# A change to a kernel

A Trainium2 kernel in raw Bass. Each change is traced through the code before it is run; then its result is given, and at the end why.

## The inputs

From the reference program:

~~~python
D_MODEL = 1024
BATCH = 1
SEQ = 1024
DEPTH = 1
N_Q_HEADS = 8
N_KV_HEADS = 2
HEAD_DIM = 64
Q_GROUP = N_Q_HEADS // N_KV_HEADS
ATTN_WIDTH = N_Q_HEADS * HEAD_DIM
KV_WIDTH = N_KV_HEADS * HEAD_DIM
WINDOW = 128
BLOCK = 128
N_BUCKETS = 32
MAX_DISTANCE = 128
NEG_INF = -1e30
SSM_WIDTH = D_MODEL // 2
SSM_GROUP = 16
SSM_GROUPS = SSM_WIDTH // SSM_GROUP
SSM_STATE = 64
DT_MIN = 1e-3
DT_MAX = 1e-1
N_BRANCHES = 2
D_FF = 4 * D_MODEL
IN_WIDTH = ATTN_WIDTH + 2 * KV_WIDTH + SSM_WIDTH + N_BRANCHES * D_MODEL
SPLITS = (ATTN_WIDTH, ATTN_WIDTH + KV_WIDTH, ATTN_WIDTH + 2 * KV_WIDTH,
          ATTN_WIDTH + 2 * KV_WIDTH + SSM_WIDTH, ATTN_WIDTH + 2 * KV_WIDTH + SSM_WIDTH + D_MODEL)
RMS_EPS = 1e-6
CHUNK = 128
A_GROUPS = 8
A_WIDTH = 512
A_HEAD = A_WIDTH // A_GROUPS
B_WIDTH = 512
CONV_WIDTH = 3
C_WIDTH = 512
POOL_WINDOWS = (2, 4, 8, 16)
C_GROUP = C_WIDTH // len(POOL_WINDOWS)
IN_TOTAL = 3 * A_WIDTH + 4 * B_WIDTH + 2 * C_WIDTH + 3 * D_MODEL
LN_EPS = 1e-5
def setup_inputs(seed=0):
    out = dict(first_inputs(seed))
    for name, value in second_inputs(seed + 1).items():
        if name != "x":
            out[name + "_2"] = value
    return out
def setup_inputs(seed=0):
    import zlib
    import numpy as np
    out = dict(_drawn_inputs(seed))
    spreads = {}
    factors = {'sinks': 6.553, 'lam_re': 8.0}
    for name, (base, spread) in spreads.items():
        noise = np.random.default_rng([zlib.crc32(name.encode()), seed]).standard_normal(out[name].shape)
        drawn = base * np.exp(spread * noise) if base else spread * noise
        out[name] = __import__('jax').numpy.asarray(drawn.astype(out[name].dtype))
    for name, factor in factors.items():
        out[name] = (out[name] * factor).astype(out[name].dtype)
    return out
~~~

## The kernel

This version passes the check below. Parts that the changes do not touch are left out, as marked.

~~~python
import concourse.bass as bass
from concourse import mybir
from contextlib import ExitStack
import numpy as np
P = 128
SEQ, D = 1024, 1024
KD = D // P
MT = SEQ // P
HALF = SEQ // 2
HEADS, KV, HD = 8, 2, 64
BUCKETS, WINDOW, MAXD = 32, 128, 128
G, C, NS = 32, 16, 64
TAU = 8
CH = SEQ // TAU
# ... lines 15 to 41 left out
PANELS.insert(-1, ([("wo", 0), ("wo", 1)], 0))
PANELS += [([("wo", i)], 1) for i in (2, 3)]
# ... lines 44 to 52 left out
pair("au", 4)
# ... lines 54 to 69 left out
WHOLE = ("wo", "w2", "v2w", "w3")
# ... lines 71 to 73 left out
for _p, (_keys, _d) in enumerate(PANELS):
# ... lines 75 to 79 left out
    for _i, _key in enumerate(_keys):
# ... lines 81 to 85 left out
for _i in range(2):
    _order.remove(("wo", _i))
    _order.insert(_order.index(("sb", 5 + _i)) + 1, ("wo", _i))
UNIT = {key: n for n, key in enumerate(_order)}
LAST_OF = [max(UNIT[key] for key in keys) + 1 for keys, d in PANELS]
PANEL_AT = {keys[0]: p for p, (keys, d) in enumerate(PANELS)}
HOME = [p for p, (keys, d) in enumerate(PANELS) if not d]
PANEL_PAST = {p: _slots[n - 2] for n, p in enumerate(_slots) if n >= 2}
# ... lines 94 to 110 left out
FILLS += [(("wo", 0), "A0"), (("wo", 1), "A1")]
for _m in range(2, MT):
    FILLS += [(("wo", _m), "A%d" % (_m % 2)), (("t1", _m - 2), "X%d" % (_m % 2))]
# ... lines 114 to 119 left out
for _m in range(MT):
    FILLS += [(("fo", FCH - 1, n, _m), BANKS4[(2 * _m + n) % 4]) for n in range(2)]
    if _m >= 3 and _m < 7:
        FILLS.append((("t2", _m - 3), "A%d" % ((_m - 3) % 2)))
FILLS += [(("t2", m), "A%d" % (m % 2)) for m in range(4, 8)]
TAIL = [("au", t) for t in range(4)] + [("v2", m) for m in range(MT)] + [("ws", 0)] + [("az", t) for t in range(4)]
# ... lines 126 to 132 left out
FILLS += [(key, ("X0", "X1", "A0", "A1")[i % 4]) for i, key in enumerate(TAIL)]
DONE = {key: n + 1 for n, (key, buf) in enumerate(FILLS)}
# ... lines 135 to 141 left out
RSTD_ORDER = [("x", m) for m in range(MT)] + [(n, m) for m in range(MT) for n in ("wo", "x1")]
# ... lines 143 to 146 left out
RSTD = {key: n + 1 for n, key in enumerate(RSTD_ORDER)}
# ... lines 148 to 160 left out
def hybrid_kernel(nc, io, out):
# ... lines 162 to 165 left out
    with ctx:
        arena = ctx.enter_context(nc.sbuf_tensor("arena", [P, 207 * 256], f32))
        ORIGIN = nc.sbuf_base - 207 * KB
        def at(name, shape, kib, dt=f32):
            return nc.alloc_sbuf_tensor_at(name, shape, dt, offset=ORIGIN + int(kib * KB))
# ... lines 171 to 174 left out
        raw = at("raw", [P, 2, KD, 2 * P], 0)
        rawk = at("rawk", [P, 2, KW, W4], 0)
        WH, WL = at("WH", [P, 2, KD, P], 16, f32r), at("WL", [P, 2, KD, P], 24, f32r)
        vec = at("vec", [P, 512], 32)
        ident = at("ident", [P, P], 34)
        XH = [at("XH0", [P, KD, HALF], 36.5, f32r), at("XH1", [P, KD, HALF], 68.5, f32r)]
        XL = [at("XL0", [P, KD, HALF], 52.5, f32r), at("XL1", [P, KD, HALF], 84.5, f32r)]
        xtok = at("xtok", [P, MT, D], 100.5)
        pre1, xn_a, junk_a = at("pre1", [P, D], 132.5), at("xn_a", [P, 2, D], 136.5), at("junk_a", [P, D], 144.5)
        QH, QL = at("QH", [P, 4, SEQ], 100.5, f32r), at("QL", [P, 4, SEQ], 116.5, f32r)
        KH, KL = at("KH", [P, SEQ], 132.5, f32r), at("KL", [P, SEQ], 136.5, f32r)
        VH, VL = at("VH", [P, MT, P], 140.5, f32r), at("VL", [P, MT, P], 144.5, f32r)
        vtmp = at("vtmp", [P, SEQ], 156.5)
        ust = [at("ust0", [P, SEQ], 168.5), at("ust1", [P, SEQ], 160.5)]
# ... lines 189 to 191 left out
        AOH, AOL = at("AOH", [P, KW, SEQ], 100.5, f32r), at("AOL", [P, KW, SEQ], 116.5, f32r)
# ... lines 193 to 198 left out
        rt = at("rt", [P, 2, PAIRS * CH // 4], 174.5)
        BBr, BBi = at("BBr", [P, PAIRS, 2, C], 174.5), at("BBi", [P, PAIRS, 2, C], 176.5)
        RC, RS = at("RC", [P, PAIRS, CH], 178.5), at("RS", [P, PAIRS, CH], 186.5)
        Bbr, Bbi = at("Bbr", [P, PAIRS, C], 194.5), at("Bbi", [P, PAIRS, C], 195.5)
        Cr, nCi = at("Cr", [P, PAIRS, C], 196.5), at("nCi", [P, PAIRS, C], 197.5)
        lam = at("lam", [P, 24, PAIRS], 198.5)
        Ar, Ai = at("Ar", [P, TAU + 1, PAIRS], 200), at("Ai", [P, TAU + 1, PAIRS], 200.5625)
        dsk, eye16 = at("dsk", [32, PAIRS], 201.125), at("eye16", [32, C], 201.1875)
        kd = at("kd", [32, PAIRS, C], 201.25)
        FXr, FXi = at("FXr", [P, PAIRS, TAU + 1, C], 34.5), at("FXi", [P, PAIRS, TAU + 1, C], 43.5)
        M1r, M1i = at("M1r", [P, PAIRS, TAU, C], 52.5), at("M1i", [P, PAIRS, TAU, C], 60.5)
        ETr, ETi = at("ETr", [P, PAIRS, P], 52.5), at("ETi", [P, PAIRS, P], 60.5)
        Hr, Hi = at("Hr", [P, PAIRS, CH], 52.5), at("Hi", [P, PAIRS, CH], 60.5)
        U, Lm = at("U", [P, G, CH], 68.5), at("Lm", [P, G, P], 84.5)
        Vr, Vi = at("Vr", [P, PAIRS // 2, CH], 132.5), at("Vi", [P, PAIRS // 2, CH], 136.5)
        Ysb = at("Ysb", [P, 2, 8, CH], 140.5)
        Dk = [at("Dk0", [P, PAIRS // 2, CH], 148.5), at("Dk1", [P, PAIRS // 2, CH], 194.5)]
        gin = [at("gin0", [P, SEQ], 152.5), at("gin1", [P, SEQ], 202.5)]
        Kt = at("Kt", [32, PAIRS, P], 156.5)
        T0, T1 = at("T0", [P, PAIRS // 2, CH], 164.5), at("T1", [P, PAIRS // 2, CH], 168.5)
# ... lines 219 to 225 stand in the diff
        WOH = [at("WOH0", [P, KD, W4], 34.5, f32r), at("WOH1", [P, KD, W4], 66.5, f32r)]
        WOL = [at("WOL0", [P, KD, W4], 50.5, f32r), at("WOL1", [P, KD, W4], 82.5, f32r)]
        WOR = at("WOR", [P, KD, W4], 50.5)
        post1, pre2 = at("post1", [P, D], 178.5), at("pre2", [P, D], 182.5)
        xr1 = [at("xr1_%d" % i, [P, D], 186.5 + 4 * i) for i in range(3)]
        xn_b = [at("xn_b0", [P, D], 198.5), at("xn_b1", [P, D], 172.5)]
        junk_b = at("junk_b", [P, D], 202.5)
        F = at("F", [P, MT, D], 34.5)
        W2H, W2L = at("W2H", [P, 2, KW, W4], 66.5, f32r), at("W2L", [P, 2, KW, W4], 82.5, f32r)
        H = at("H", [P, 5, 2, SEQ], 164.5, f32r)
        HS = at("HS", [P, 5, 2, SEQ], 164.5)
        post2, pre3 = at("post2", [P, D], 180.5), at("pre3", [P, D], 184.5)
        xr2 = [at("xr2_%d" % m, [P, D], (116.5 + 4 * m if m < 4 else 148.5 if m == 4 else 34.5 + 4 * (m - 5)))
               for m in range(MT)]
        junk_c = at("junk_c", [P, W4], 98.5)
        V2WH, V2WL = at("V2WH", [P, KD, W4], 34.5, f32r), at("V2WL", [P, KD, W4], 50.5, f32r)
        V2, Y = at("V2", [P, MT, W4], 164.5), at("Y", [P, KW, SEQ], 180.5)
        wst, wsr = at("wst", [P, 8, P], 196.5), at("wsr", [P, 8, P], 66.5)
        lng, lnb = at("lng", [P, W4], 200.5), at("lnb", [P, W4], 202.5)
        bsb, cnt = at("bsb", [P, KW, P], 204.5), at("cnt", [P, KW, 16], 206.5)
        Ga, Sa = at("Ga", [P, 2, SEQ], 34.5), at("Sa", [P, 2, SEQ], 42.5)
        M = at("M", [P, KD, SEQ], 34.5)
        BH, BL = at("BH", [P, KW, SEQ], 66.5, f32r), at("BL", [P, KW, SEQ], 82.5, f32r)
        Gm = at("Gm", [P, 4, SEQ], 164.5)
        W3H, W3L = at("W3H", [P, KD, D], 100.5, f32r), at("W3L", [P, KD, D], 132.5, f32r)
        NH = [at("NH0", [P, KW, SEQ], 180.5, f32r), at("NH1", [P, KW, SEQ], 164.5, f32r)]
        NL = at("NL", [P, KD, SEQ], 34.5, f32r)
# ... lines 253 to 274 left out
        g_scr, m_scr = dram("g_scr", [16 * P, SEQ]), dram("m_scr", [KD * P, SEQ])
        x1_scr, x2_scr = dram("x1_scr", [SEQ, D]), dram("x2_scr", [SEQ, D])
        u_scr, y_scr = dram("u_scr", [P, G * CH]), dram("y_scr", [W4, SEQ])
# ... lines 278 to 287 left out
        xt_hi, rel_set = sem("xt_hi"), sem("rel_set")
# ... lines 289 to 301 left out
        z_act, zh_ready, zl_ready = sem("z_act"), sem("zh_ready"), sem("zl_ready")
        glu_mul, z2h, z2l = sem("glu_mul"), sem("z2_hi"), sem("z2_lo")
        merge_in, wo_in = [sem(f"merge{i}_loaded") for i in range(5)], sem("wo_loaded")
        m_sum, mh_ready, ml_ready = sem("m_sum"), sem("mh_ready"), sem("ml_ready")
# ... lines 306 to 326 left out
        def freed(eng, key):
            eng.wait_ge(evicted[BUF[key]], TURN[key] + 1)
# ... lines 329 to 332 left out
        def in_time(t):
            return t.rearrange("p (h t) -> p h t", t=TAU)
        def by_time(t):
            return t.rearrange("p (t h) -> p h t", t=TAU)
# ... lines 337 to 347 left out
        def _(sp):
# ... lines 349 to 356 left out
            def panel(key, src):
                s = panel_free(key)
                dst = rawk[:, s] if key[0] == "w2" else raw[:, s, 0:DEPTH_K.get(key[0], KD), :]
# ... lines 360 to 372 left out
            with nc.allow_non_contiguous_dma("small parameters"):
                for g2 in range(2):
                    dst = slice(g2 * NS, (g2 + 1) * NS)
                    for n, name in enumerate(("lam_re", "lam_im")):
# ... lines 377 to 386 left out
                for n, name in enumerate(("c_re", "c_im")):
# ... lines 388 to 457 left out
            def z_load(b):
                sp.wait_ge(y_out[b % 2], 16 * TAU * (b // 2 + 1))
                sp.dma_start(Z[:, b, :], y_scr[b * P:(b + 1) * P, :]).then_inc(z_in[b], 16)
# ... lines 461 to 471 left out
            z_load(3)
            panel(("gl", 2), wg[:, :, 256:512])
            gate_in(7)
            def merge_load(f):
                if f >= 5:
                    sp.wait_ge(ml_ready, f - 4)
                sp.dma_start(gs[f % 5][:], g_scr[(8 + f) * P:(9 + f) * P, :]).then_inc(merge_in[f % 5], 16)
                sp.dma_start(mi[f % 5][:], m_scr[f * P:(f + 1) * P, :]).then_inc(merge_in[f % 5], 16)
            sp.wait_ge(h_ready, 2)
            filled(sp, ("k", 1))
            sp.wait_ge(m_out[0], 64)
            sp.wait_ge(m_out[1], 64)
            wsb = io["w_ssm_branch"].rearrange("o (k p) n -> p (o k) n", p=P)
            wo1 = io["w_out"].rearrange("o (k p) n -> p (o k) n", p=P)
            panel(("sb", 0), wsb[:, :, 0:256])
            merge_load(0)
            merge_load(1)
            panel(("sb", 2), wsb[:, :, 256:512])
            merge_load(2)
            panel(("sb", 4), wsb[:, :, 512:768])
            sp.wait_ge(glu_mul, 4)
            merge_load(3)
            merge_load(4)
            filled(sp, ("gl", 3))
            assert state[0] == PANEL_AT["wo", 0]
            state[0] += 1
            sp.dma_start(WOR[:], wo1[:, :, 0:W4]).then_inc(wo_in, 16)
            panel(("sb", 6), wsb[:, :, 768:1024])
            for f in range(5, 8):
                merge_load(f)
            panel(("wo", 2), wo1[:, :, 512:768])
            sp.wait_ge(ml_ready, 5)
            sp.dma_start(post1[:], bass.AP(io["norm_mix_post"].tensor, 0, [[0, P], [1, D]])).then_inc(rows1_in, 16)
            sp.dma_start(pre2[:], bass.AP(io["norm_mlp_pre"].tensor, 0, [[0, P], [1, D]])).then_inc(rows1_in, 16)
            for m in range(2):
                sp.dma_start(xr1[m][:], xv[:, m, :]).then_inc(xr1_in[m], 16)
            for i in range(3, 4):
                panel(("wo", i), wo1[:, :, 256 * i:256 * (i + 1)])
            wf1 = io["w_ff_in"].rearrange("o (k p) n -> p (o k) n", p=P)
            wf2 = io["w_ff_out"].rearrange("o (k p) n -> p (o k) n", p=P)
            def fi_panel(t):
                panel(("fi", t), wf1[:, :, P * t:P * (t + 2)])
            def w2_panel(c, n):
                panel(("w2", 2 * c + n), wf2[:, KW * c:KW * (c + 1), W4 * n:W4 * (n + 1)])
            fi_panel(0)
            for m in range(2, MT):
                if m == 2:
                    sp.wait_ge(ml_ready, 8)
# ... lines 520 to 535 left out
            panel(("au", 0), w2[:, :, A_U:A_U + 256])
# ... lines 537 to 543 left out
            panel(("au", 2), w2[:, :, A_U + 256:A_U + 512])
            panel(("v2w", 0), w2[:, :, A_V:A_V + 256])
            for m in range(5, MT):
                filled(sp, ("t2", m - 5))
# ... lines 548 to 605 left out
        def _(act):
            state = [0]
            A = nc.scalar.activation
            def whole_home(key):
                n, i = key
                if n == "wo":
# ... lines 612 to 617 left out
            def hi(key):
# ... lines 619 to 625 left out
                if key in RING:
                    r, kb = RING[key], DEPTH_K.get(key[0], KD)
                    if r >= 2:
                        filled(act, RING_KEYS[r - 2])
                    A(unit_home(WH[:, r % 2, 0:kb, :], key), unit_of(raw[:, SLOT[p], 0:kb, :], key, i),
                      ACT.Copy).then_inc(w_hi, 1)
                else:
# ... lines 633 to 635 left out
                    A(whole_home(key), src, ACT.Copy).then_inc(w_hi, 1)
# ... lines 637 to 651 left out
            def xt_high(tag, m, dst):
                filled(act, (tag, m))
                A(dst, psum((tag, m)).rearrange("p (k t) -> p k t", k=KD), ACT.Copy).then_inc(xt_hi, 1)
# ... lines 655 to 670 left out
            def q_high(t):
                filled(act, ("q", t))
                A(QH[:, t, :], psum(("q", t)), ACT.Copy).then_inc(q_hi, 1)
# ... lines 674 to 680 left out
            A(brow[:], psum(("brow", 0))[0:HEADS, 0:ROWLEN], ACT.Copy).then_inc(evicted["X1"], 1)
# ... lines 682 to 692 left out
            A(KH[:], psum(("kv", 0)), ACT.Copy).then_inc(k_hi, 1)
# ... lines 694 to 698 left out
            A(vtmp[:], psum(("kv", 1)), ACT.Copy).then_inc(evicted["A1"], 1)
            def u_copy(t):
# ... lines 701 to 705 left out
                A(unperm(ust[t % 2][:]), perm(psum(("u", t))), ACT.Copy).then_inc(evicted[BUF["u", t]], 1)
# ... lines 707 to 709 left out
            A(VH[:], psum(("vt", 0)).rearrange("p (m n) -> p m n", m=MT), ACT.Copy).then_inc(v_hi, 1)
# ... lines 711 to 737 left out
            for u, (n, g) in enumerate(UNITS16):
# ... lines 739 to 746 left out
                A(PTH[:, half], psum(("pt", u)).rearrange("p (h j t) -> p h j t", h=2, j=4)[:, half], ACT.Copy
# ... lines 748 to 753 left out
                hp = slice(g * HD, (g + 1) * HD)
                A(AOH[hp, :, n * P:(n + 1) * P], psum(("o", u))[hp].rearrange("p (j t) -> p j t", j=4), ACT.Copy
                  ).then_inc(ao_hi, 1)
            for b in range(4):
                filled(act, ("et", b))
                A((ETr, ETi)[b // 2][:, (b % 2) * 8:(b % 2) * 8 + 8, :],
                  psum(("et", b)).rearrange("p (a t) -> p a t", a=8), ACT.Copy).then_inc(evicted[BUF["et", b]], 1)
            def attn_store(f):
                freed(act, ("at", f))
                act.dma_start(m_scr[f * P:(f + 1) * P, :], gin[f % 2][:]).then_inc(m_out[f % 2], 16)
            def kernel_copy(h):
                filled(act, ("k", h))
                A(Kt[:, 8 * h:8 * h + 8, :], psum(("k", h))[0:32, :].rearrange("p (a m) -> p a m", a=8), ACT.Copy
                  ).then_inc(evicted[BUF["k", h]], 1)
            def y_copy(b):
                filled(act, ("y", b))
                if b >= 2:
                    act.wait_ge(y_out[b % 2], 16 * TAU)
                A(Ysb[:, b % 2].rearrange("p (a b) t -> p b a t", b=2),
                  psum(("y", b)).rearrange("p (b a t) -> p b a t", b=2, a=4), ACT.Copy
# ... lines 774 to 784 stand in the diff
            hi(("at", 2))
            attn_store(0)
            hi(("at", 3))
            attn_store(1)
            hi(("at", 4))
            hi(("at", 5))
            attn_store(2)
            y_copy(0)
            y_copy(1)
            hi(("at", 6))
            attn_store(3)
            attn_store(4)
            y_copy(2)
            y_copy(3)
            gelu(0)
            gelu(1)
            hi(("at", 7))
            attn_store(5)
            gelu(2)
            hi(("gl", 0))
            gelu(3)
            attn_store(6)
            hi(("gl", 1))
            attn_store(7)
            for t in range(KW):
                hi((("gl", t + 2) if t < 2 else ("sb", t - 2)))
                filled(act, ("gl", t))
                if t >= 2:
# ... lines 813 to 819 stand in the diff
                if f in (3, 4):
                    hi(("wo", f - 3))
                act.wait_ge(m_sum, f + 1)
                A(XBH[:, :, f, :], wide(gs[f % 5][:]), ACT.Copy).then_inc(mh_ready, 1)
            filled(act, ("sb", 7))
            hi(("wo", 2))
            hi(("wo", 3))
            def o_square(m):
                filled(act, ("wo", m))
                mean_square(m, psum(("wo", m)), junk_b[:], ssA[:, m:m + 1], sqA)
            def x1_square(m):
                act.wait_ge(x1_made, m + 1)
                act.dma_start(x1_scr[m * P:(m + 1) * P, :], xr1[m % 3][:]).then_inc(x1_out[m % 3], 16)
                if m == 0:
                    act.wait_ge(sqA, 1)
                mean_square(m, xr1[m % 3][:], xn_b[m % 2][:], ssB[:, m:m + 1], sqB)
            def t1_high(m):
                xt_high("t1", m, XBH[:, m // 4, :, tok(m)])
            for m in range(MT):
                o_square(m)
# ... lines 840 to 848 left out
            for c in range(FCH):
                for T in range(0 if c == 0 else 4 * c + 1, min(4 * c + 5, 4 * FCH)):
                    if T:
                        follow(("fi", T))
                    if T == min(4 * c + 4, 4 * FCH - 1):
                        for n in range(2):
                            if c == 0:
                                filled(act, ("wo", 7))
# ... lines 857 to 868 left out
                    A(H[:, T % 5, 0, :], HS[:, T % 5, 1, :], ACT.Copy).then_inc(hidden_hi, 1)
                if c == 0:
                    for n in range(2):
                        for m in range(MT):
                            filled(act, ("fo", 0, n, m))
                            A(F[:, m, W4 * n:W4 * (n + 1)], psum(("fo", 0, n, m)), ACT.Copy
                              ).then_inc(evicted[BUF["fo", 0, n, m]], 1)
            hi(("au", 0))
            hi(("au", 1))
# ... lines 878 to 886 left out
            def t2_high(m):
# ... lines 888 to 891 left out
                xt_high("t2", m, XBH[:, m // 4, :, tok(m)])
# ... lines 893 to 904 left out
            def gelu_u(t):
                filled(act, ("au", t))
                A(Y[:, t, :], psum(("au", t)), ACT.Gelu_apprx_tanh).then_inc(evicted[BUF["au", t]], 1)
            hi(("au", 2))
            gelu_u(0)
            hi(("au", 3))
            gelu_u(1)
            filled(act, ("t2", 7))
# ... lines 913 to 920 left out
            for m in range(MT):
                filled(act, ("v2", m))
                A(V2[:, m, :], psum(("v2", m))[:, 0:W4], ACT.Gelu_apprx_tanh).then_inc(evicted[BUF["v2", m]], 1)
            filled(act, ("ws", 0))
            A(wst[:], psum(("ws", 0)).rearrange("p (g t) -> p g t", g=8), ACT.Copy).then_inc(evicted[BUF["ws", 0]], 1)
# ... lines 926 to 934 left out
            for t in range(KW):
                act.wait_ge(sg_mul, t + 1)
                A(BH[:, t, :], Sa[:, t % 2, :], ACT.Copy).then_inc(branch_hi, 1)
# ... lines 938 to 963 left out
            def high_m(f):
# ... lines 965 to 968 left out
                A(NH[f // KW][:, f % KW, :], M[:, f, :], ACT.Copy).then_inc(m_hi, 1)
            act.wait_ge(branch_hi, 4)
            branch_merge("a")
            for i, key in enumerate([(n, t) for n in ("bx", "bc", "bb", "bz") for t in range(4)]):
                hi(RING_KEYS[RING[key] + 2])
                j = key[1]
                if key[0] == "bx":
                    filled(act, key)
                    A(Y[:, j, :], psum(key), ACT.Copy).then_inc(evicted[BUF[key]], 1)
                if key[0] == "bz":
# ... lines 979 to 982 left out
                    A(BH[:, j, :], Y[:, j, :], ACT.Copy).then_inc(branch_hi, 1)
            branch_merge("b")
            for key in [(n, t) for n in ("cx", "cz", "pl") for t in range(4)]:
# ... lines 986 to 989 left out
                if key[0] == "cx":
                    act.wait_ge(branch_lo, 8)
                    A(Y[:, j, :], psum(key), ACT.Copy).then_inc(evicted[BUF[key]], 1)
                    act.wait_ge(c_pooled, j + 1)
                    A(BH[:, j, :], Gm[:, 2 + j % 2, :], ACT.Copy).then_inc(branch_hi, 1)
                elif key[0] == "cz":
                    A(Y[:, j, :], psum(key), ACT.Silu).then_inc(evicted[BUF[key]], 1)
                else:
                    freed(act, key)
                    A(BH[:, j, :], Gm[:, j % 2, :], ACT.Copy).then_inc(branch_hi, 1)
            branch_merge("c")
            for f in range(4, KD):
# ... lines 1002 to 1015 left out
        def _(dve):
# ... lines 1017 to 1026 left out
            def whole_home(key):
                n, i = key
                if n == "wo":
# ... lines 1030 to 1033 left out
            def lo(key):
# ... lines 1035 to 1038 left out
                if key in RING:
                    r, kb = RING[key] % 2, DEPTH_K.get(key[0], KD)
                    TT(unit_home(WL[:, r, 0:kb, :], key), unit_of(raw[:, SLOT[p], 0:kb, :], key, i),
                       unit_home(WH[:, r, 0:kb, :], key).bitcast(f32), ALU.subtract).then_inc(w_lo, 1)
                else:
# ... lines 1044 to 1047 left out
                    TT(low, src, high.bitcast(f32), ALU.subtract).then_inc(w_lo, 1)
# ... lines 1049 to 1056 left out
            def xt_low(tag, m, dst, high):
                xt[0] += 1
                dve.wait_ge(xt_hi, xt[0])
                TT(dst, psum((tag, m)).rearrange("p (k t) -> p k t", k=KD), high.bitcast(f32), ALU.subtract
# ... lines 1061 to 1082 left out
            def q_low(t):
                dve.wait_ge(q_hi, t + 1)
                TT(QL[:, t, :], psum(("q", t)), QH[:, t, :].bitcast(f32), ALU.subtract).then_inc(evicted[BUF["q", t]], 1)
# ... lines 1086 to 1105 left out
            TT(KL[:], psum(("kv", 0)), KH[:].bitcast(f32), ALU.subtract).then_inc(evicted["A0"], 1)
# ... lines 1107 to 1109 left out
            TT(VL[:], psum(("vt", 0)).rearrange("p (m n) -> p m n", m=MT), VH[:].bitcast(f32), ALU.subtract
# ... lines 1111 to 1113 left out
            def soft(u):
# ... lines 1115 to 1131 left out
                TT(es[:, c:c + 4], sink[:, 4 * g:4 * g + 4], mx[:, c:c + 4], ALU.subtract).then_inc(nm_ready, 1)
# ... lines 1133 to 1145 left out
            for u, (n, g) in enumerate(UNITS16):
# ... lines 1147 to 1149 left out
                TT(PTL[:, half], psum(("pt", u)).rearrange("p (h j t) -> p h j t", h=2, j=4)[:, half],
                   PTH[:, half].bitcast(f32), ALU.subtract).then_inc(evicted["A1"], 1)
# ... lines 1152 to 1157 left out
                TT(AOL[hp, :, sl], psum(("o", u))[hp].rearrange("p (j t) -> p j t", j=4), AOH[hp, :, sl].bitcast(f32),
                   ALU.subtract).then_inc(evicted[BUF["o", u]], 1)
# ... lines 1160 to 1174 left out
            for h in range(2):
# ... lines 1176 to 1189 left out
                n = mark(TT(vi, t0, t1, ALU.subtract))
# ... lines 1191 to 1193 left out
                n = mark(nc.vector.tensor_tensor_scan(vi, flat(Dk[h][:]), vi, 0.0, ALU.mult, ALU.add))
                lo(("at", 2 + 2 * h))
                gate_attn(2 * h)
                a, b = slice(1, CH), slice(0, CH - 1)
                mark(nc.vector.memset(Hr[:, pr, 0:1], 0.0))
                mark(nc.vector.memset(Hi[:, pr, 0:1], 0.0))
                after(n)
                mark(TT(Hr[:, pr, a], Vr[:, :, b], RC[:, pr, b], ALU.mult))
                n0 = mark(TT(T0[:, :, b], Vi[:, :, b], RS[:, pr, b], ALU.mult))
                mark(TT(Hi[:, pr, a], Vr[:, :, b], RS[:, pr, b], ALU.mult))
                n1 = mark(TT(T1[:, :, b], Vi[:, :, b], RC[:, pr, b], ALU.mult))
                after(n0)
                after(mark(TT(Hr[:, pr, a], Hr[:, pr, a], T0[:, :, b], ALU.subtract)))
                TT(Hi[:, pr, a], Hi[:, pr, a], T1[:, :, b], ALU.add).then_inc(h_ready, 1)
                if h == 0:
                    lo(("at", 3))
                    gate_attn(1)
            gate_attn(3)
            lo(("at", 5))
            gate_attn(4)
# ... lines 1214 to 1220 stand in the diff
            lo(("at", 7))
            z_low(2)
            lo(("gl", 0))
            gate_attn(6)
            z_low(3)
            lo(("gl", 1))
            gate_attn(7)
# ... lines 1228 to 1237 stand in the diff
            for f in range(8):
                if f < 6:
                    lo(("sb", f + 2))
                filled(dve, ("sb", f))
                dve.wait_ge(merge_in[f % 5], 32 * (f // 5 + 1))
                TT(gs[f % 5][:], psum(("sb", f)), gs[f % 5][:], ALU.mult).then_inc(evicted[BUF["sb", f]], 1)
                if f:
                    merge_low(f - 1)
                freed(dve, ("sb", f))
                TT(gs[f % 5][:], gs[f % 5][:], mi[f % 5][:], ALU.add).then_inc(m_sum, 1)
                if f in (3, 4):
                    lo(("wo", f - 3))
            merge_low(7)
            lo(("wo", 2))
            lo(("wo", 3))
            dve.wait_ge(rows1_in, 32)
            for m in range(MT):
                if m >= 2:
                    filled(dve, ("t1", m - 2))
                rstd("wo", m)
                STT(xn_b[m % 2][:], psum(("wo", m)), frA[:, m:m + 1], post1[:], ALU.mult, ALU.mult
                    ).then_inc(evicted[BUF["wo", m]], 1)
                dve.wait_ge(xr1_in[m % 3], 16 * (m // 3 + 1))
                freed(dve, ("wo", m))
# ... lines 1262 to 1277 left out
            for c in range(FCH):
                for T in range(0 if c == 0 else 4 * c + 1, min(4 * c + 5, 4 * FCH)):
# ... lines 1280 to 1289 left out
                    TT(H[:, T % 5, 1, :], S, H[:, T % 5, 0, :].bitcast(f32), ALU.subtract).then_inc(hidden_lo, 1)
# ... lines 1291 to 1294 left out
            lo(("au", 0))
            lo(("au", 1))
# ... lines 1297 to 1304 left out
            def t2_low(m):
# ... lines 1306 to 1308 left out
                xt_low("t2", m, XBL[:, m // 4, :, tok(m)], XBH[:, m // 4, :, tok(m)])
# ... lines 1310 to 1325 left out
            lo(("au", 2))
            lo(("au", 3))
# ... lines 1328 to 1332 left out
            for m in range(MT):
# ... lines 1334 to 1338 left out
                link(TS(vt, vt, mv[:, 0:1], lnr[:, m:m + 1], ALU.subtract, ALU.mult))
                link(TT(vt, vt, lng[:], ALU.mult))
                TT(vt, vt, lnb[:], ALU.add).then_inc(ln_done, 1)
            for t in range(4):
                lo(("az", t + 2) if t < 2 else ("ag", t - 2))
                freed(dve, ("az", t))
                freed(dve, ("au", t))
                TT(Y[:, t, :], Y[:, t, :], Ga[:, t % 2, :], ALU.mult).then_inc(a_product, 1)
            for t in range(KW):
# ... lines 1348 to 1357 left out
                TT(BL[:, t, :], S, BH[:, t, :].bitcast(f32), ALU.subtract).then_inc(branch_lo, 1)
# ... lines 1359 to 1385 left out
            def low_m(f):
                dve.wait_ge(m_hi, f + 1)
                TT(NL[:, f, :], M[:, f, :], NH[f // KW][:, f % KW, :].bitcast(f32), ALU.subtract).then_inc(m_lo, 1)
            branch_merge("a")
            for key in [(n, t) for n in ("bx", "bc", "bb", "bz") for t in range(4)]:
# ... lines 1391 to 1395 left out
                if key[0] == "bc":
# ... lines 1397 to 1403 left out
                    link(STT(Yj[:, 1:], Gj[:, :SEQ - 1], cw[:, KW + j:KW + j + 1], Yj[:, 1:], ALU.mult, ALU.add))
                    STT(Yj[:, 2:], Gj[:, :SEQ - 2], cw[:, j:j + 1], Yj[:, 2:], ALU.mult, ALU.add).then_inc(b_convolved, 1)
# ... lines 1406 to 1409 left out
                else:
# ... lines 1411 to 1415 left out
                    TT(BL[:, j, :], Yj, BH[:, j, :].bitcast(f32), ALU.subtract).then_inc(branch_lo, 1)
            branch_merge("b")
            dve.wait_ge(m_added, 8)
            for key in [(n, t) for n in ("cx", "cz", "pl") for t in range(4)]:
# ... lines 1420 to 1422 left out
                if key[0] == "cx":
# ... lines 1424 to 1426 left out
                    while shift < w:
                        dst = Gm[:, n % 2, :]
                        mark(TT(dst[:, shift:], src[:, shift:], src[:, :SEQ - shift], ALU.add))
# ... lines 1430 to 1434 left out
                    STT(Gm[:, 2 + j % 2, :], src, 1.0 / w, Yj, ALU.mult, ALU.subtract).then_inc(c_pooled, 1)
                    dve.wait_ge(branch_hi, 8 + j + 1)
                    dve.wait_ge(c_pooled, j + 1)
                    TT(BL[:, j, :], Gm[:, 2 + j % 2, :], BH[:, j, :].bitcast(f32), ALU.subtract).then_inc(branch_lo, 1)
                elif key[0] == "pl":
# ... lines 1440 to 1446 left out
                    TT(BL[:, j, :], Gm[:, j % 2, :], BH[:, j, :].bitcast(f32), ALU.subtract).then_inc(branch_lo, 1)
            branch_merge("c")
            for f in range(4, KD):
# ... lines 1450 to 1481 left out
        def _(pe):
# ... lines 1483 to 1487 left out
            def end(ins, *keys):
                for key in keys:
                    assert FILLS[state[0]][0] == key, (FILLS[state[0]], key)
                    state[0] += 1
                ins.then_inc(tile_done, len(keys))
# ... lines 1493 to 1496 left out
            def xb(k, h):
# ... lines 1498 to 1500 left out
            def product(dst, key, x, k, h):
                r, kb = RING[key] % 2, DEPTH_K.get(key[0], KD)
# ... lines 1503 to 1506 left out
            def half_passes(key, x, h, low, late):
                r, kb, dst = RING[key] % 2, DEPTH_K.get(key[0], KD), psum(key)[:, HALF * h:HALF * (h + 1)]
                for k in range(kb):
                    mm(dst, WH[:, r, k, :], x(k, h)[0], start=(k == 0), stop=False)
                low()
                for k in range(kb):
                    mm(dst, WL[:, r, k, :], x(k, h)[0], start=False, stop=False)
                late()
                for k in range(kb):
                    last = mm(dst, WH[:, r, k, :], x(k, h)[1], start=False, stop=(k == kb - 1))
                return last
            def half_tile(key, x, h, ks=None):
                kb, dst = DEPTH_K.get(key[0], KD), psum(key)
                if dst.shape[1] > HALF:
                    dst = dst[:, HALF * h:HALF * (h + 1)]
                for k in ks or range(kb):
                    last = product(dst, key, x, k, h)
                return last
            def tile(key, x, each=None):
                begin(key)
                pe.wait_ge(w_lo, UNIT[key] + 1)
                for k in range(DEPTH_K.get(key[0], KD)):
                    if each:
                        each(k)
                    for h in range(2):
                        last = product(psum(key)[:, HALF * h:HALF * (h + 1)], key, x, k, h)
                end(last, key)
            def two_tiles(first, second, x, each):
                kb = DEPTH_K.get(first[0], KD)
                for ks in (range(kb - 1), (kb - 1,)):
                    for key in (first, second):
                        if ks[0] == 0:
                            begin(key)
                            pe.wait_ge(w_lo, UNIT[key] + 1)
                        for k in ks:
                            each(k)
                            for h in range(2):
                                last = product(psum(key)[:, HALF * h:HALF * (h + 1)], key, x, k, h)
                        if ks[-1] == kb - 1:
                            end(last, key)
            def turn_tokens(key, src):
                begin(key)
                for k in range(KD):
                    last = nc.tensor.transpose(psum(key)[:, k * P:(k + 1) * P], src[:, k * P:(k + 1) * P], ident[:])
                end(last, key)
# ... lines 1552 to 1555 left out
            def q_half(t, h, ks=None):
                if h == 0 and (ks is None or ks[0] == 0):
# ... lines 1558 to 1561 left out
                return half_tile(("q", t), xa, h, ks)
            def q_passes(t, h):
                def token_lows():
                    for m in (2, 3):
                        freed(pe, ("t", 4 * h + m))
# ... lines 1567 to 1569 left out
                pe.wait_ge(xt_hi, 4 * h + 4)
                return half_passes(("q", t), xa, h, lambda: pe.wait_ge(w_lo, UNIT["q", t] + 1), token_lows)
# ... lines 1572 to 1579 left out
            q_half(1, 0, range(6, KD))
            end(q_passes(0, 1), ("q", 0))
            end(q_half(1, 1), ("q", 1))
# ... lines 1583 to 1586 left out
            end(mm(psum(("brow", 0))[0:HEADS, 0:ROWLEN], rel[:], bsel[:], start=True, stop=True), ("brow", 0))
            tile(("q", 3), xa)
            pe.wait_ge(ssm_loaded, 16 * 17)
            for n in range(2):
                begin(("ct", n))
                for t in range(4):
                    last = nc.tensor.transpose(psum(("ct", n))[:, t * P:(t + 1) * P],
                                               Cn[:, n, t].rearrange("p a s -> p (a s)"), ident[:])
                end(last, ("ct", n))
# ... lines 1596 to 1602 left out
            def scores(u):
# ... lines 1604 to 1611 left out
                for j in range(4):
                    for a, b in ((QH, KH), (QH, KL), (QL, KH)):
                        last = mm(psum(("s", u))[:, j * 256 + lo_:(j + 1) * 256], a[hp, j, tq], b[hp, tk],
                                  start=(a is QH and b is KH), stop=(a is QL))
                end(last, ("s", u))
            def gate(i):
# ... lines 1618 to 1622 left out
                end(half_tile(key, xa, i // 16), key)
            scores(0)
            tile(("u", 3), xa)
            for u, (n, g) in enumerate(UNITS16):
# ... lines 1627 to 1630 left out
                for h in halves:
                    for j in range(4):
                        b = (4 * h + j) * P
                        last = nc.tensor.transpose(psum(("pt", u))[:, b:b + P], prob[:, j, h * P:(h + 1) * P], ident[:])
                end(last, ("pt", u))
# ... lines 1636 to 1642 left out
                for h in halves:
                    for a, b in ((VH, PTH), (VH, PTL), (VL, PTH)):
                        last = mm(psum(("o", u)), a[:, n - 1 + h, :], b[:, h].rearrange("p j t -> p (j t)"),
                                  start=(h == halves[0] and a is VH and b is PTH), stop=(h == 1 and a is VL))
                end(last, ("o", u))
            pe.wait_ge(m1_ready, 1)
            for b in range(4):
# ... lines 1650 to 1656 left out
                for a in range(8):
                    last = nc.tensor.transpose(psum(("et", b))[:, a * P:(a + 1) * P],
                                               (M1r, M1i)[b // 2][:, (b % 2) * 8 + a].rearrange("p t c -> p (t c)"), ident[:])
                end(last, ("et", b))
            ao = of(AOH, AOL)
            def chunk_inputs(h):
                begin(("cr", h))
                begin(("ci", h))
                for a in range(8):
                    for g2 in range(2):
                        pp = slice(g2 * NS, (g2 + 1) * NS)
                        for key, e in ((("cr", h), ETr), (("ci", h), ETi)):
                            last = mm(psum(key)[pp, a * P:(a + 1) * P], e[:, 8 * h + a, pp], U[:, 2 * (8 * h + a) + g2, :],
                                      start=True, stop=True)
                end(last, ("cr", h), ("ci", h))
            def skip_kernels(h):
                begin(("k", h))
                for a in range(8):
                    dst = psum(("k", h))[0:32, a * P:(a + 1) * P]
                    for n, (bb, fx) in enumerate(((BBr, FXr), (BBi, FXi))):
                        last = mm(dst, bb[:, 8 * h + a].rearrange("p b c -> p (b c)"),
                                  fx[:, 8 * h + a, 0:TAU].rearrange("p t c -> p (t c)"), start=(n == 0), stop=(n == 1))
                end(last, ("k", h))
# ... lines 1680 to 1686 left out
            def carried(b):
                pe.wait_ge(h_ready, b // 2 + 1)
                for a in range(4):
                    pr = 4 * b + a
                    for fx, state in ((FXr, Hr), (FXi, Hi)):
                        for g2 in range(2):
                            pp = slice(g2 * NS, (g2 + 1) * NS)
                            last = mm(psum(("y", b))[:, g2 * 512 + a * P:g2 * 512 + (a + 1) * P],
                                      fx[pp, pr, 1:].rearrange("p t c -> p (t c)"), state[pp, pr, :], start=False,
                                      stop=(a == 3 and fx is FXi))
                end(last, ("y", b))
# ... lines 1698 to 1705 left out
            tile(("at", 0), ao)
            tile(("at", 1), ao)
            pe.wait_ge(u_in[1], 16)
            chunk_inputs(1)
            tile(("at", 2), ao)
            tile(("at", 3), ao)
# ... lines 1712 to 1716 left out
            tile(("at", 4), ao)
            for b in (2, 3):
                inside(b)
            for b in (2, 3):
                carried(b)
            for f in (5, 6, 7):
                tile(("at", f), ao)
            two_tiles(("gl", 0), ("gl", 1), of(ZH, ZL), lambda k: pe.wait_ge(zl_ready, k + 1))
            tile(("gl", 2), of(ZH, ZL))
            tile(("gl", 3), of(ZH, ZL))
            two_tiles(("sb", 0), ("sb", 1), of(Z2H, Z2L), lambda k: pe.wait_ge(z2l, k + 1))
            for f in range(2, 8):
                tile(("sb", f), of(Z2H, Z2L))
            def token_tile(dst, x, wh, wl, m, each=None, kb=KD, ks=None):
                for k in ks or range(kb):
                    if each:
                        each(k)
                    xh, xl = x(k, m)
                    mm(dst, xh, wh(k), start=(k == 0), stop=False)
                    mm(dst, xh, wl(k), start=False, stop=False)
                    last = mm(dst, xl, wh(k), start=False, stop=(k == kb - 1))
# ... lines 1738 to 1759 stand in the diff
                t1_turn(m - 2)
            def first_half(key, x, tag, h, ks=None):
                if h == 0 and (ks is None or ks[0] == 0):
                    begin(key)
                    pe.wait_ge(w_lo, UNIT[key] + 1)
                for m in (2, 3):
                    freed(pe, (tag, 4 * h + m))
                return half_tile(key, x, h, ks)
            first_half(("fi", 0), xb, "t1", 0)
            t1_turn(6)
            first_half(("fi", 1), xb, "t1", 0, range(6))
            t1_turn(7)
            first_half(("fi", 1), xb, "t1", 0, range(6, KD))
            def token_lows():
                for m in (6, 7):
                    freed(pe, ("t1", m))
            pe.wait_ge(xt_hi, 2 * MT)
            end(half_passes(("fi", 0), xb, 1, lambda: None, token_lows), ("fi", 0))
            end(first_half(("fi", 1), xb, "t1", 1), ("fi", 1))
            def out_part(c, n, m, ks=range(KW)):
                key = ("fo", c, n, m)
                if ks[0] == 0:
# ... lines 1782 to 1791 left out
                last = token_tile(psum(key), tokens, lambda k: W2H[:, n, k, :], lambda k: W2L[:, n, k, :], m,
                                  hidden if n == 0 and m == 0 else None, KW, ks)
                if ks[-1] == KW - 1:
                    end(last, key)
            def key_buf(m):
                return BANKS4[m][:2]
            def t2_turn(m):
# ... lines 1799 to 1801 left out
                turn_tokens(("t2", m), F[:, m, :])
            for c in range(FCH):
                for T in range(2 if c == 0 else 4 * c + 1, min(4 * c + 5, 4 * FCH)):
                    tile(("fi", T), xb)
                if c < FCH - 1:
                    for n in range(2):
                        for m in range(MT):
                            out_part(c, n, m)
            for ks in (range(KW - 1), (KW - 1,)):
                for m in range(2):
                    for n in range(2):
                        out_part(FCH - 1, n, m, ks)
            for m in range(2, MT):
                out_part(FCH - 1, 0, m)
                out_part(FCH - 1, 1, m)
                if 3 <= m < 7:
                    t2_turn(m - 3)
            t2_turn(4)
            t2_turn(5)
            for b in ("X0a", "X0b"):
                free_of(b, ("au", 0))
            first_half(("au", 0), xb, "t2", 0)
            t2_turn(6)
            for b in ("X1a", "X1b"):
                free_of(b, ("au", 1))
# ... lines 1827 to 1833 stand in the diff
            pe.wait_ge(w_lo, UNIT["v2w", 1] + 1)
            for m in range(MT):
                key = ("v2", m)
                begin(key)
                end(token_tile(psum(key)[:, 0:W4], xb_tokens, lambda k: V2WH[:, k, :], lambda k: V2WL[:, k, :], m), key)
            pe.wait_ge(ws_in, 16)
            begin(("ws", 0))
            for g in range(8):
                last = nc.tensor.transpose(psum(("ws", 0))[:, g * P:(g + 1) * P], wsr[:, g, :], ident[:])
            end(last, ("ws", 0))
            for t in range(4):
                tile(("az", t), xb)
            pe.wait_ge(ln_done, MT)
            pe.wait_ge(ws_m, 1)
            for t in range(KW):
                begin(("sg", t))
                for n in range(MT):
                    for h in range(2):
                        g = 2 * t + h
                        last = mm(psum(("sg", t))[h * 64:(h + 1) * 64, n * P:(n + 1) * P], V2[:, n, g * 64:(g + 1) * 64],
                                  wst[:, g, :], start=True, stop=True)
                end(last, ("sg", t))
            branch = of(BH, BL)
            def branch_merge(s):
                n = "abc".index(s)
                for key in merge_tiles(s):
                    if key[0][1] == "g":
                        tile(key, xb)
# ... lines 1862 to 1864 left out
            for name in ("bx", "bc", "bb", "bz"):
                for t in range(4):
                    tile((name, t), xb)
            branch_merge("b")
            for name in ("cx", "cz"):
                for t in range(4):
                    tile((name, t), xb)
# ... lines 1872 to 1885 left out
            for n in range(2):
                for m in range(2):
                    last = w3_half(m, n)
                    if n:
                        end(last, ("w3", m))
            for m in range(2, MT):
# ... lines 1892 to 1895 left out
                else:
                    end(w3_half(m, 1), ("w3", m))
        @block.gpsimd
        def _(pool):
# ... lines 1900 to 1933 left out
            link(TS(T1, T1, ROUND, None, ALU.subtract))
            link(TS(T2, T1, P1, None, ALU.mult))
            link(TT(PHI, PHI, T2, ALU.subtract))
            link(TS(T2, T1, P2, None, ALU.mult))
            link(TT(PHI, PHI, T2, ALU.subtract))
            link(TS(T2, T1, P3, None, ALU.mult))
            link(TT(PHI, PHI, T2, ALU.subtract))
# ... lines 1941 to 1944 left out
            link(TT(T3, T1, T3, ALU.subtract))
# ... lines 1946 to 1968 left out
            link(TT(T1, T1, T2, ALU.subtract))
            link(TT(FI, T1, T3, ALU.mult))
            def cmul(dr, di, ar, ai, br, bi, t1, t2):
                link(TT(t1, ar, br, ALU.mult))
                link(TT(t2, ai, bi, ALU.mult))
                link(TT(t1, t1, t2, ALU.subtract))
                link(TT(t2, ar, bi, ALU.mult))
                link(TT(di, ai, br, ALU.mult))
                link(TT(di, di, t2, ALU.add))
# ... lines 1978 to 1998 left out
            while m < CH:
                parts = max(1, PAIRS * m // 512)
                for h in range(parts):
                    n = PAIRS // parts
                    pr = slice(n * h, n * (h + 1))
                    t1, t2 = (rt[:, i, 0:n * m].rearrange("p (a m) -> p a m", m=m) for i in (0, 1))
                    wr, wi = (w[:, pr].rearrange("p (a o) -> p a o", o=1).to_broadcast([P, n, m]) for w in (CS, SN))
                    cmul(RC[:, pr, m:2 * m], RS[:, pr, m:2 * m], RC[:, pr, 0:m], RS[:, pr, 0:m], wr, wi, t1, t2)
# ... lines 2007 to 2014 left out
            for n in range(TAU + 1):
# ... lines 2016 to 2021 left out
                link(TT(FXi[:, :, n, :], c1_, c2_, ALU.subtract))
# ... lines 2023 to 2027 left out
            for t in range(TAU):
# ... lines 2029 to 2032 left out
                link(TT(M1r[:, :, t, :], c1_, c2_, ALU.subtract))
# ... lines 2034 to 2047 left out
            for m in range(MT):
                pool.wait_ge(sqA, m + 1)
                rstd(("wo", m), col(frA, m), col(ssA, m))
# ... lines 2051 to 2088 left out
def kernel(**inputs):
# ... lines 2090 to 2096 left out
    out = nc.dram_tensor("out", (1, SEQ, D), mybir.dt.float32, kind="ExternalOutput").ap()
# ... lines 2098 to 2100 left out
~~~

## The check

Each version is built for the chip and then run in the instruction-level simulator with its race detector on. The run must end, and the outputs must be finite and agree with the reference within bounds. A version can fail by a data race, a semaphore race, a deadlock, NaN or inf, wrong values, a read of memory that it has not written, or a refusal by the build. The simulator fills memory that was never written with NaN and refuses most reads of bytes that still belong to an earlier tile.

## Change 1, to the kernel above

~~~diff
--- before.py
+++ after.py
@@ -219,7 +219,8 @@
         Z = at("Z", [P, KW, SEQ], 178.5)
         ZH, ZL = at("ZH", [P, KW, SEQ], 34.5, f32r), at("ZL", [P, KW, SEQ], 50.5, f32r)
         Z2H, Z2L = at("Z2H", [P, KW, SEQ], 66.5, f32r), at("Z2L", [P, KW, SEQ], 82.5, f32r)
-        sg1 = at("sg1", [P, 2, SEQ], 132.5)
+        sg1 = at("sg1", [P, 2, SEQ], 178.5)
+        Zn = [at("Zn%d" % i, [P, SEQ], o) for i, o in enumerate((156.5, 160.5, 132.5, 136.5))]
         gs = [at("gs%d" % i, [P, SEQ], o) for i, o in enumerate((164.5, 168.5, 194.5, 178.5, 186.5))]
         mi = [at("mi%d" % i, [P, SEQ], o) for i, o in enumerate((172.5, 202.5, 198.5, 182.5, 190.5))]
         XBH, XBL = at("XBH", [P, 2, KD, HALF], 100.5, f32r), at("XBL", [P, 2, KD, HALF], 132.5, f32r)
@@ -774,11 +775,11 @@
                   ).then_inc(evicted[BUF["y", b]], 1)
             def gelu(t):
                 act.wait_ge(z_in[t], 16)
-                A(Z[:, t, :], Z[:, t, :], ACT.Gelu_apprx_tanh).then_inc(z_act, 1)
+                A(in_time(Zn[t][:]), by_time(Z[:, t, :]), ACT.Gelu_apprx_tanh).then_inc(z_act, 1)
                 if t == 0:
                     filled(act, ("y", 3))
                 act.wait_ge(z_act, t + 1)
-                A(ZH[:, t, :], Z[:, t, :], ACT.Copy).then_inc(zh_ready, 1)
+                A(ZH[:, t, :], Zn[t][:], ACT.Copy).then_inc(zh_ready, 1)
             act.wait_ge(s_read, 16)
             kernel_copy(0)
             kernel_copy(1)
@@ -813,7 +814,7 @@
                     act.wait_ge(z2l, t - 1)
                 A(sg1[:, t % 2, :], psum(("gl", t)), ACT.Sigmoid).then_inc(evicted[BUF["gl", t]], 1)
                 act.wait_ge(glu_mul, t + 1)
-                A(in_time(Z2H[:, t, :]), by_time(sg1[:, t % 2, :]), ACT.Copy).then_inc(z2h, 1)
+                A(Z2H[:, t, :], sg1[:, t % 2, :], ACT.Copy).then_inc(z2h, 1)
             for f in range(8):
                 if f < 6:
                     hi(("sb", f + 2))
@@ -1214,7 +1215,7 @@
             lo(("at", 6))
             def z_low(t):
                 dve.wait_ge(zh_ready, t + 1)
-                TT(ZL[:, t, :], Z[:, t, :], ZH[:, t, :].bitcast(f32), ALU.subtract).then_inc(zl_ready, 1)
+                TT(ZL[:, t, :], Zn[t][:], ZH[:, t, :].bitcast(f32), ALU.subtract).then_inc(zl_ready, 1)
             z_low(0)
             z_low(1)
             gate_attn(5)
@@ -1228,10 +1229,9 @@
             for t in range(KW):
                 lo(("gl", t + 2) if t < 2 else ("sb", t - 2))
                 freed(dve, ("gl", t))
-                TT(sg1[:, t % 2, :], sg1[:, t % 2, :], Z[:, t, :], ALU.mult).then_inc(glu_mul, 1)
+                TT(sg1[:, t % 2, :], sg1[:, t % 2, :], Zn[t][:], ALU.mult).then_inc(glu_mul, 1)
                 dve.wait_ge(z2h, t + 1)
-                TT(in_time(Z2L[:, t, :]), by_time(sg1[:, t % 2, :]), in_time(Z2H[:, t, :]).bitcast(f32), ALU.subtract
-                   ).then_inc(z2l, 1)
+                TT(Z2L[:, t, :], sg1[:, t % 2, :], Z2H[:, t, :].bitcast(f32), ALU.subtract).then_inc(z2l, 1)
             def merge_low(f):
                 dve.wait_ge(mh_ready, f + 1)
                 TT(XBL[:, :, f, :], wide(gs[f % 5][:]), XBH[:, :, f, :].bitcast(f32), ALU.subtract).then_inc(ml_ready, 1)
@@ -1738,22 +1738,22 @@
                 return last
             def xb_tokens(k, m):
                 return XBH[:, m // 4, k, tok(m)], XBL[:, m // 4, k, tok(m)]
-            def wo_half(m, n):
-                if n == 0:
+            def wo_half(m, n, ks=range(KD)):
+                if n == 0 and ks[0] == 0:
                     begin(("wo", m))
                 if m < 2:
                     pe.wait_ge(w_lo, UNIT["wo", 2 * n + 1] + 1)
                 return token_tile(psum(("wo", m))[:, W4 * n:W4 * (n + 1)], xb_tokens, lambda k: WOH[n][:, k, :],
                                   lambda k: WOL[n][:, k, :], m,
-                                  (lambda k: pe.wait_ge(ml_ready, k + 1)) if m == 0 and n == 0 else None)
+                                  (lambda k: pe.wait_ge(ml_ready, k + 1)) if m == 0 and n == 0 else None, ks=ks)
             def t1_turn(m):
                 pe.wait_ge(xn1, m + 1)
                 turn_tokens(("t1", m), xn_b[m % 2][:])
-            for n in range(2):
+            for ks in (range(KD - 1), (KD - 1,)):
                 for m in range(2):
-                    last = wo_half(m, n)
-                    if n:
-                        end(last, ("wo", m))
+                    wo_half(m, 0, ks)
+            for m in range(2):
+                end(wo_half(m, 1), ("wo", m))
             for m in range(2, MT):
                 wo_half(m, 0)
                 end(wo_half(m, 1), ("wo", m))
@@ -1827,7 +1827,11 @@
             first_half(("au", 1), xb, "t2", 0, range(KW))
             t2_turn(7)
             first_half(("au", 1), xb, "t2", 0, range(KW, KD))
-            end(first_half(("au", 0), xb, "t2", 1), ("au", 0))
+            def token_lows():
+                for m in (6, 7):
+                    freed(pe, ("t2", m))
+            pe.wait_ge(xt_hi, 3 * MT)
+            end(half_passes(("au", 0), xb, 1, lambda: None, token_lows), ("au", 0))
             end(first_half(("au", 1), xb, "t2", 1), ("au", 1))
             tile(("au", 2), xb)
             tile(("au", 3), xb)
~~~

### Trace

1. Hunks in diff order.
   - Hunk 1 moves `sg1` from 132.5 to 178.5 KiB and adds four `Zn` tiles at 156.5, 160.5, 132.5 and 136.5.
   - Hunk 2 makes `gelu` write `Zn[t]` through `in_time`/`by_time`, and `ZH` now copies from `Zn[t]`.
   - Hunk 3 makes the `Z2H` copy read `sg1` plainly.
   - Hunk 4 makes `z_low` read `Zn[t]`.
   - Hunk 5 makes the GLU multiply read `Zn[t]` and the `Z2L` subtract read plainly.
   - Hunk 6 splits the first half of `wo` tiles 0 and 1 into k 0..6 and k 7.
   - Hunk 7 runs the second token half of `("au", 0)` through `half_passes`, behind `xt_hi` 24.

2. Bytes of hunk 1. A `[P, SEQ]` fp32 row is 4 KiB per partition. `Z` with KW panels (`W4` over 128, four) covers 178.5 to 194.5: `Z[:,0]` 178.5, `Z[:,1]` 182.5, `Z[:,2]` 186.5, `Z[:,3]` 190.5. So `sg1[:,0]` is exactly the bytes of `Z[:,0]`, and `sg1[:,1]` those of `Z[:,1]`. The other tenants there are `gs[3]` at 178.5, `mi[3]` at 182.5, `gs[4]` at 186.5 and `mi[4]` at 190.5. `Zn` shares with `Kt` (156.5 to 164.5), `Vr` (132.5), `Vi` (136.5) and later `XBL` (132.5 to 164.5).

3. Does the sigmoid overwrite `Z[:,0]` while it is still wanted? After the change the only printed compute reader of `Z[:,t]` is `A(in_time(Zn[t][:]), by_time(Z[:, t, :]), ...).then_inc(z_act, 1)`. ScalarE itself executes `act.wait_ge(z_act, t + 1)` right after, for t = 0..3, and the `sg1` writes follow on the same engine. The reads have completed by then.

4. Does `gelu` write `Zn` over live data? ScalarE runs `y_copy(3)` before `gelu(0)`, and `y_copy` opens with `filled(act, ("y", b))`. Tile y3 finishes after `carried(3)`, which waited `h_ready` 2, and `h_ready` 2 comes from the last DVE op that uses `Vr`/`Vi`. That frees 132.5 and 136.5. For `Kt`, the lines that turn it into `Lm` are left out; `inside(3)` precedes the end of y3, but its body is not printed, so nothing is concluded there.

5. Is the new order of values right? `by_time` on the input names element (h, t) at t*128+h; `in_time` on the output puts it at h*8+t. The old code did that same permutation at `Z2H`/`Z2L`. The multiply, however, now pairs natural-order `Zn` with `sg1` from the GL matmul, whose moving operand is natural-order `ZH`/`ZL`, so columns agree, and `Z2` comes out natural as before. Both views are 3-D with equal shape. Values hold.

6. Who reads `sg1`, and until when? For each t the sequence is:
   - ScalarE: sigmoid into `sg1[:, t % 2, :]`, inc evicted.
   - DVE: multiply in place, inc `glu_mul`.
   - ScalarE: `act.wait_ge(glu_mul, t + 1)`, then `A(Z2H[:, t, :], sg1[:, t % 2, :], ACT.Copy).then_inc(z2h, 1)`.
   - DVE: `dve.wait_ge(z2h, t + 1)`, then `TT(Z2L[:, t, :], sg1[:, t % 2, :], ...)`, inc `z2l`.

   So two reads of `sg1` come after the `glu_mul` increment. For t = 3 the slot is 1, bytes 182.5 to 186.5, and those reads start only once `glu_mul` is 4.

7. Who writes 182.5 next? On the sync queue: `sp.wait_ge(glu_mul, 4)`, then `merge_load(3)`, then `merge_load(4)`. In `merge_load(3)`, f is below 5, so the `ml_ready` wait is skipped, and the two DMAs issue at once: `gs[3]` to 178.5 and `mi[3]` to 182.5. Does any wait in between cover `z2h` 4 or `z2l` 4? None is printed between that wait and the two DMAs; the helper's body is complete on the page. The printed waits earlier on this queue do not imply it either: none counts work that follows `glu_mul` 4, and `z2h` 4 happens after `glu_mul` 4: the copy itself waits for it.

8. Run it at t = 3. DVE finishes the fourth multiply and `glu_mul` becomes 4. Two parties are released: ScalarE, to read 182.5 to 186.5 for `Z2H[:,3]`, and the sync queue, whose DMA of `m_scr` rows writes 182.5 to 186.5. After ScalarE, DVE reads the same 4 KiB again for `Z2L[:,3]`. Nothing orders the DMA against either read. Before the change `sg1` sat at 132.5, and `glu_mul` 4 was the right release for `Z`, since the multiply was its last reader; now the last reader of that range is the `Z2L` subtract.

9. Is `gs[3]` on slot 0 also exposed? Slot 0's last use is t = 2. DVE issues `Z2L` for t = 2 before the t = 3 multiply, and that waited `z2h` 3, so ScalarE's copy is done. The Trainium skill's page on VectorE says its queue is strict FIFO and an op drains before an unheld successor starts in general, with caveats. Slot 0 looks ordered enough. `gs[4]` and `mi[4]` lie on `Z[:,2]` and `Z[:,3]`, whose last reads are the gelus, long finished.

10. Could the simulated timing hide it? The page on DMA gives about 2 µs of fixed cost per DMA, most of it completion latency. The `Z2H` copy of 1024 columns takes about a microsecond on ScalarE and the subtract follows, so bytes might even land after the reads begin. A race detector works on missing order, and the order is missing on every schedule.

11. `XBL` over `Zn`: `merge_low(0)` writes at 132.5 and 148.5 on DVE after all four multiplies on the same DVE queue, and behind `mh_ready`. ScalarE's `ZH` reads of `Zn` finished before `zh_ready`, on which `z_low` waited. This closes.

12. Hunk 6: for `ks = range(7)`, wo0 starts at k = 0 with `start`, then wo1; for `(7,)` each gets `stop`. `begin` runs only with `ks[0] == 0`. The two tiles are in A0 and A1, so no group shares a bank, and each n half is its own 512-column bank. The second n half starts only after the first closed. `end` is called for wo0, then wo1, which matches `FILLS`.

13. Hunk 7: `xt_hi` counts 8 for x, 8 for t1, 8 for t2, so 24 means every t2 high copy is done. `token_lows` waits for t2 6 and 7 before the `XBL` reads. The weights of `("au", 0)` were waited for in `first_half` with h = 0. The bank for h = 1 opens with `start` at k = 0. It closes.

14. Weighing: the one certain fault is `mi[3]`'s DMA into `sg1[:,1]` while the t = 3 `Z2H` copy and `Z2L` subtract may still read it. It holds on every schedule, as no wait follows `glu_mul` 4. Wrong values would be a consequence only if the DMA lands early. The forecast is that the race detector reports a data race there.

Verdict before the run: it fails with a data race (chance of passing: 4 in 100).

### Result

The version failed with a data race.

~~~text
RaceCondition: Single-core race (core 0)
WRITE(mi3_139) without proper synchronization with prior op READ(sg1_126) which is Activation instruction #303, but this WRITE is only synchronized with Activation instructions through #302. The current op is SDMA packets on HWDGE queue of SP (qSPDynamicHW) engines 0,1,2,3,4,5,6,7,8,9,10,11,12,13,14,15 (#167 on engine 0).
Prior Instruction I-1355 : ACT Activation wait:S[glu_mul]>=4 out=[dt.float32r@Z2H_124_set+3072:[[4096, 128], [1, 1024]]] in=[dt.float32@sg1_126_set+1024:[[2048, 128], [1, 1024]], 0, 1, 0] func=ActivationFunctionType.Copy  update:S[z2_hi]++1
Current Instruction I-428 :  SP DMACopy out=[dt.float32@mi3_139_set:[[1024, 128], [1, 1024]]] in=[dt.float32@m_scr_set+393216:[[1024, 128], [1, 1024]]] queue=qSPDynamicHW mode=Copy oob_is_err=True cce_op=AluOpType.bypass single_packet=False ant_dge_precooked=True  update:S[merge3_loaded]+=16
~~~

## Trying a fix

Steps 7 and 8 found this. `WRITE(mi3_139)` is `I-428`, the `merge_load(3)` DMA; `READ(sg1_126)` is `I-1355`, ScalarE's t = 3 copy, waiting `glu_mul` 4. Releasing it needs `z2l` 4, which follows both remaining readers, since DVE waited `z2h` 4.

~~~diff
--- before.py
+++ after.py
@@ -491,5 +491,5 @@
             merge_load(2)
             panel(("sb", 4), wsb[:, :, 512:768])
-            sp.wait_ge(glu_mul, 4)
+            sp.wait_ge(z2l, 4)
             merge_load(3)
             merge_load(4)
~~~

`z2l` gets one increment per t, so 4 is its final count; it covers the multiply, the `Z2H` copy and the `Z2L` subtract, for `gs[3]` as well as `mi[3]`. No new cycle appears: the t = 3 readers need no panel or load queued behind this wait. The remaining risk is a fault hidden behind the first one, chiefly `Zn[0]` and `Zn[1]` over `Kt`, whose readers are left out, or something in hunks 6 and 7. Chance of passing: 86 in 100.

The patched version passed the check.

The pass confirms that `z2l` 4 orders `merge_load(3)` behind the slot's readers, and that `Zn` over `Kt` and hunks 6 and 7 hide nothing the check sees; no run tested those hunks alone, and the patched version was not run on a chip. It is a cure. It gives up the overlap of those loads with the t = 3 copy and subtract, also for `gs[4]` and `mi[4]`, which did not need it.

## Why change 1 failed

The rule, from the code and the message, is that an overwrite must be ordered after every read of the old bytes. The wait for `glu_mul` 4 covered only the multiply, which also releases the t = 3 copy. Before the change `sg1` lay at 132.5, clear of `gs[3]` and `mi[3]`. A chip is exposed too: the Trainium skill's architecture overview calls unsynced concurrent access to the same memory a real hazard. Whether the bytes land in time is not run.

The trace in hindsight. The forecast was right. Steps 6 to 8 decided it.

Step 2, "The other tenants there are" four tiles, is false: `RC`, `RS`, `post1`, `pre2` and `H`, among others, also use those bytes. Step 4, "the last DVE op that uses `Vr`/`Vi`", is false: `h_ready` rides on the add of `Hi` and `T1`, which reads neither and comes later. Step 9 credits "strict FIFO" to the VectorE page; the TensorE and PSUM pages state it. Its "an op drains before an unheld successor starts" is false too: the VectorE page says that a next op that is not held starts earlier, and only a held one waits for every earlier op to finish.

Step 4 left `Kt` open because `inside` is not printed; the patched version keeps `Zn` there and passes, which settles it for the checker. The message blames `mi3`, not `gs3`, consistent with step 9.

To carry over. When a buffer is moved onto bytes that a DMA reloads, find every reader of the moved buffer and check that the DMA is ordered after each of them, for example by a wait that counts an increment of the last reader or of an operation ordered after it. An increment of an earlier step that also releases a reader does not give that order.
